# A change to a kernel

A Trainium2 kernel in Tile for eight cores. Each change is traced through the code before it is run; then its result is given, and at the end why.

## The inputs

From the reference program:

~~~python
D_MODEL = 1024
BATCH = 1
SEQ = 256
DEPTH = 2
N_A_LAYERS = DEPTH // 2
N_B_LAYERS = DEPTH - N_A_LAYERS
HEAD_DIM = 64
SB_HEADS = D_MODEL // HEAD_DIM
NSA_HEADS = D_MODEL // HEAD_DIM
NSA_KV_HEADS = 4
NSA_GROUP = NSA_HEADS // NSA_KV_HEADS
N_BRANCHES = 3
ROPE_DIMS = HEAD_DIM // 4
ROPE_THETA = 500000.0
D_FF = -(-8 * D_MODEL // (3 * 256)) * 256
Q_BLOCK = 128
SEL_Q_BLOCK = 64
CMP_BLOCK = 32
CMP_STRIDE = 16
CMP_HIDDEN = 4 * HEAD_DIM
SEL_BLOCK = 64
N_SEL = 8
N_LOCAL_SEL = 2
WINDOW = 512
EPS = 1e-6
NEG = -1e30
FORCE = 1e4
kernel_name = 'hybrid_stickbreak_nsa_yoco'
_drawn_inputs = setup_float32
def setup_float32(seed: int = 0) -> dict:
    key = jax.random.key(0)
    ks = jax.random.split(key, 22)
    f32 = jnp.float32
    def dense(k, shape):
        return jax.random.normal(k, shape, f32) * shape[-2] ** -0.5
    def gain(k, shape):
        return 1.0 + 0.02 * jax.random.normal(k, shape, f32)
    H, G, Dh = NSA_HEADS, NSA_KV_HEADS, HEAD_DIM
    return {
        'x': jax.random.normal(ks[0], (BATCH, SEQ, D_MODEL), f32),
        'ffn1_norm': gain(ks[1], (DEPTH, D_MODEL)),
        'ffn1_w_in': dense(ks[2], (DEPTH, D_MODEL, 2 * D_FF)),
        'ffn1_w_out': dense(ks[3], (DEPTH, D_FF, D_MODEL)),
        'mix_norm': gain(ks[4], (DEPTH, D_MODEL)),
        'ffn2_norm': gain(ks[5], (DEPTH, D_MODEL)),
        'ffn2_w_in': dense(ks[6], (DEPTH, D_MODEL, 2 * D_FF)),
        'ffn2_w_out': dense(ks[7], (DEPTH, D_FF, D_MODEL)),
        'sb_w_qkv': dense(ks[8], (N_A_LAYERS, D_MODEL, 3 * SB_HEADS * Dh)),
        'sb_w_out': dense(ks[9], (N_A_LAYERS, SB_HEADS * Dh, D_MODEL)),
        'kv_norm': gain(ks[10], (D_MODEL,)),
        'nsa_w_kv': dense(ks[11], (D_MODEL, 2 * N_BRANCHES * G * Dh)),
        'nsa_k_norm': gain(ks[12], (N_BRANCHES, Dh)),
        'cmp_pos_k': 0.1 * jax.random.normal(ks[13], (CMP_BLOCK, Dh), f32),
        'cmp_pos_v': 0.1 * jax.random.normal(ks[14], (CMP_BLOCK, Dh), f32),
        'cmp_k_w1': dense(ks[15], (CMP_BLOCK * Dh, CMP_HIDDEN)),
        'cmp_k_w2': dense(ks[16], (CMP_HIDDEN, Dh)),
        'cmp_v_w1': dense(ks[17], (CMP_BLOCK * Dh, CMP_HIDDEN)),
        'cmp_v_w2': dense(ks[18], (CMP_HIDDEN, Dh)),
        'nsa_w_in': dense(ks[19], (N_B_LAYERS, D_MODEL, H * Dh + N_BRANCHES * H)),
        'nsa_q_norm': gain(ks[20], (N_B_LAYERS, Dh)),
        'nsa_w_out': dense(ks[21], (N_B_LAYERS, H * Dh, D_MODEL)),
    }
def setup_float32(seed=0):
    import zlib
    import numpy as np
    out = dict(_drawn_inputs(seed))
    spreads = {}
    factors = {'ffn1_norm': 4.698,
     'mix_norm': 4.026,
     'ffn2_norm': 5.656,
     'kv_norm': 8.0,
     'nsa_k_norm': 8.0,
     'cmp_pos_k': 8.0,
     'cmp_pos_v': 23.049,
     'nsa_q_norm': 8.0}
    for name, (base, spread) in spreads.items():
        noise = np.random.default_rng([zlib.crc32(name.encode()), seed]).standard_normal(out[name].shape)
        drawn = base * np.exp(spread * noise) if base else spread * noise
        out[name] = __import__('jax').numpy.asarray(drawn.astype(out[name].dtype))
    for name, factor in factors.items():
        out[name] = (out[name] * factor).astype(out[name].dtype)
    return out
def setup_inputs():
    return {k: jnp.asarray(v).astype(jnp.bfloat16) for k, v in setup_float32(0).items()}
~~~

## The kernel

This version passes the check below. Parts that the changes do not touch are left out, as marked.

~~~python
import numpy as np
import concourse.bass as bass
from concourse import mybir
F32 = mybir.dt.float32
F16 = mybir.dt.float16
BF = mybir.dt.bfloat16
ALU = mybir.AluOpType
ACTF = mybir.ActivationFunctionType
AX = mybir.AxisListType
EPS = 1e-6
NEG = -1e30
T = 128
FF = 352
TRIES = 300
FILL = 0.75
def input_shard_spec():
    return {}
def _tables():
    inv = (np.float32(500000.0) ** (-np.arange(0, 16, 2, dtype=np.float32) / np.float32(16))).astype(np.float32)
    p = np.arange(128)
    tab = np.zeros((128, 242), np.float32)
    for i, pos in enumerate((p, p + 128, p * 16 + 31)):
        ang = pos.astype(np.float32)[:, None] * inv[None, :]
        c, s = np.cos(ang), np.sin(ang)
        tab[:, 64 * i:64 * i + 64] = 1.0
        tab[:, 64 * i:64 * i + 16] = np.concatenate([c, c], axis=1)
        tab[:, 192 + 16 * i:208 + 16 * i] = np.concatenate([-s, s], axis=1)
    tab[:, 240] = (p >= 31) * 0.5
    tab[:, 241] = 0.5
    msk = np.zeros((128, 128 * 2 + 32), np.float32)
    t = p[:, None]
    s = p[None, :]
    msk[:, 0:128] = np.where(s >= t, NEG, 0.0)
    msk[:, 128:256] = np.where(s > t, NEG, 0.0)
    c = np.arange(16)[None, :]
    for k in range(2):
        ok = (16 * c + 31 <= t + 128 * k) & (c < 15)
        msk[:, 256 + 16 * k:272 + 16 * k] = np.where(ok, 0.0, NEG)
    return tab, msk
class _PT:
    def __init__(self, make, shape, dt):
        self.make, self.shape, self.dt, self.tile = make, shape, dt, None
        self.users = 0
    @property
    def t(self):
        if self.tile is None:
            self.tile = self.make(self.shape, self.dt)
        return self.tile
class _Plan:
    LAT = {"PE": 195, "DVE": 130, "ACT": 140, "POOL": 75, "LINK": 500, "EXT": 0}
    def __init__(self):
        self.ops, self.lastw, self.readers = [], {}, {}
        self.ch = 0
    def op(self, eng, dur, fn, r=(), w=(), lead=0):
        i = len(self.ops)
        bank = lambda k: k[0] if isinstance(k, tuple) and isinstance(k[0], _PT) else k
        r, w = list(dict.fromkeys(map(bank, r))), list(dict.fromkeys(map(bank, w)))
        preds, banks = set(), set()
        for k in r:
            if k in self.lastw:
                preds.add(self.lastw[k])
            rd = self.readers.setdefault(k, [])
            if isinstance(k, _PT):
                preds.update(x for x in rd if self.ops[x]["eng"] != eng)
            rd.append(i)
        for k in w:
            if k in self.lastw:
                preds.add(self.lastw[k])
            preds.update(x for x in self.readers.get(k, ()) if x != i)
            self.lastw[k] = i
            self.readers[k] = []
        for k in tuple(r) + tuple(w):
            if isinstance(k, _PT):
                banks.add(k)
        for b in banks:
            b.users += 1
        self.ops.append(dict(eng=eng, dur=dur, fn=fn, preds=preds, banks=banks, lead=lead, ch=self.ch, w=[str(x)[-40:] for x in w]))
    def schedule(self, prio, nbanks, window):
        ops, succ = self.ops, self.succ
        n = len(ops)
# ... lines 81 to 86 left out
        def fits(o):
            new = sum(1 for b in o["banks"] if b not in live)
            return new == 0 or len(live) + new <= nbanks
# ... lines 90 to 165 left out
def kernel(tc, ins, outs):
    nc = tc.nc
    pe, dve, act, pool_e, sp = nc.tensor, nc.vector, nc.scalar, nc.gpsimd, nc.sync
# ... lines 169 to 174 left out
    G = [list(range(8))]
    from contextlib import ExitStack
    with ExitStack() as es:
        W = es.enter_context(tc.sbuf_pool(name="w", bufs=1))
        R = es.enter_context(tc.sbuf_pool(name="recv", bufs=1))
        PS = es.enter_context(tc.psum_pool(name="ps", bufs=8))
        plan = _Plan()
        op = plan.op
        def mkps(shape, dt):
            return PS.tile(shape, dt, name="ps", tag="ps")
        def ps(shape, dt=F32):
            return _PT(mkps, shape, dt)
        temps = {}
        def tmp(name, shape, dt):
            if name not in temps:
                temps[name] = W.tile(shape, dt, name=name)
            return temps[name]
        def D(n, k=1.04):
            return 70 + k * n
        def A(n, extra=0):
            return 55 + 0.84 * n + extra
        def M(passes, cols):
            return passes * max(30, cols * 0.515)
        es.enter_context(tc.manual_schedule())
        pid = sp.partition_id()
        pidv = dve.partition_id()
        clock = [2300.0]
        recording = [True]
        queue = []
        depth = [0]
        def load(eng, out, in_, tok=None, us=0.3):
            ins_ = eng.dma_start(out=out, in_=in_)
            if eng is sp:
                if depth[0]:
                    tc.add_manual_dep(ins_.ins, queue[-depth[0]].ins.name, mybir.DependencyInfo(mybir.DependencyClass.Sync, mybir.DependencyReason.DATA), reason="bounded load queue")
                queue.append(ins_)
            if eng is sp:
                clock[0] += 1000 * max(us, {0: 0.56, 2: 1.25, 3: 0.85, 4: 0.65, 6: 0.57}[depth[0]]) * 1.03
            if tok is not None and recording[0]:
                op("EXT:" + str(tok), clock[0] + 1700, None, w=[tok])
        wsrc = W.tile([128, 256], BF, name="wsrc")
        dve.memset(wsrc[:], 0.5)
        smalls = []
        def small(out, in_, tok=None, us=0):
            smalls.append(1)
            k = ("issue", len(smalls))
            op("POOL", 540, lambda: pool_e.dma_start(out=out, in_=in_), r=[("issue", len(smalls) - 1)], w=[k])
            if tok is not None:
                op("EXT:s" + str(tok), 6000, None, r=[k], w=[tok])
        xn_in = W.tile([128, 2, 1024], BF, name="xn_in")
        xsrc = ins["x"][0].rearrange("(c p) d -> p c d", p=128)
        id16 = W.tile([128, 128], F16, name="id16")
        idbf = W.tile([128, 128], BF, name="idbf")
        gA_rows = W.tile([8, 128], BF, name="gA_rows")
        gO_rows = W.tile([8, 128], BF, name="gO_rows")
        msk = W.tile([128, 288], BF, name="msk")
        tab = W.tile([128, 242], F32, name="tab")
        xo_in = W.tile([128, 2, 128], BF, name="xo_in")
        own = bass.ds(pid * 128, 128)
        dve.memset(gO_rows[:], 0.0)
        load(act, xn_in[:, 0, :], xsrc[:, 0, :], "x0", 0)
        load(act, idbf[:], msk_d[:, 288:416], "idbf", 0)
        load(act, gA_rows[:], ins["ffn1_norm"][0].rearrange("(k p) -> k p", p=128), "gA_rows", 0)
        load(act, id16[:], id16_d[:, :], "id16", 0)
        owna = bass.ds(pool_e.partition_id() * 128, 128)
        win, wout = {}, {}
        def load_in(L, name, l):
            t_ = W.tile([128, 8, 2 * FF], BF, name="win" + L, tag="win" + {"B1": "A0"}.get(L, L))
            src = ins[name][l].rearrange("(k p) f -> p k f", p=128)
            for j in range(2):
                for q in range(4):
                    load(sp, t_[:, 2 * q:2 * q + 2, j * FF:(j + 1) * FF], src[:, 2 * q:2 * q + 2, bass.ds(pid * FF + j * 2816, FF)],
                         ("win", L, j) if q == 3 else None, 0.6)
            win[L] = t_
        def load_out(L, name, l):
            t_ = W.tile([128, 3, 1024], BF, name="wout" + L, tag="wout" + {"B1": "A0"}.get(L, L))
            src = ins[name][l]
            for k in range(2):
                load(sp, t_[:, k, :], src[bass.ds(pid * FF + k * 128, 128), :], None, 0.8)
            load(sp, t_[0:96, 2, :], src[bass.ds(pid * FF + 256, 96), :], ("wout", L), 0.6)
            wout[L] = t_
        load_in("A0", "ffn1_w_in", 0)
        load(sp, xn_in[:, 1, :], xsrc[:, 1, :], "x1", 0.8)
        load_out("A0", "ffn1_w_out", 0)
        load(sp, xo_in[:], xsrc[:, :, own], "xo", 0.2)
        small(gO_rows[0:2, :], ins["ffn1_norm"][:, owna])
        small(gO_rows[2:4, :], ins["mix_norm"][:, owna])
        small(gO_rows[4:6, :], ins["ffn2_norm"][:, owna])
        small(gO_rows[6:7, :], ins["kv_norm"].rearrange("(o d) -> o d", o=1)[:, owna], "gO_rows")
        wqkv = W.tile([128, 8, 384], BF, name="wqkv")
        depth[0] = 6
        s_ = ins["sb_w_qkv"][0].rearrange("(k p) f -> p k f", p=128)
        for j in range(3):
            for q in range(2):
                load(sp, wqkv[:, 4 * q:4 * q + 4, j * 128:(j + 1) * 128], s_[:, 4 * q:4 * q + 4, bass.ds(pid * 128 + j * 1024, 128)],
                     ("wqkv", j) if q else None, 0.75)
        small(msk[:], msk_d[:, 0:288], "msk")
        wsbo = W.tile([128, 1024], BF, name="wsbo")
        load(sp, wsbo[:], ins["sb_w_out"][0][own, :], "wsbo", 0.8)
        load_in("B0", "ffn2_w_in", 0)
        load_out("B0", "ffn2_w_out", 0)
        depth[0] = 2
        load_in("A1", "ffn1_w_in", 1)
        load_out("A1", "ffn1_w_out", 1)
        depth[0] = 3
        wkv = W.tile([128, 8, 384], BF, name="wkv")
        s_ = ins["nsa_w_kv"].rearrange("(k p) f -> p k f", p=128)
        grp = (pid // 2) * 64
        for dst, src in ((0, 2), (1, 4), (2, 3), (3, 5), (4, 0), (5, 1)):
            load(sp, wkv[:, :, dst * 64:(dst + 1) * 64], s_[:, :, bass.ds(grp + src * 256, 64)], "wkv" if dst == 5 else None, 0.75)
        small(tab[:], tab_d[:, :], "tab", 0.4)
        gk = W.tile([128, 3, 64], BF, name="gk")
        small(gk[:], ins["nsa_k_norm"][:, :].partition_broadcast(128), "gk")
        gq = W.tile([128, 1, 64], BF, name="gq")
        small(gq[:], ins["nsa_q_norm"][:, :].partition_broadcast(128), "gq")
        w1, w2 = {}, {}
        posin = W.tile([32, 2, 2, 64], BF, name="posin")
        for i, s in enumerate("kv"):
            w1[s] = W.tile([128, 16, 256], BF, name="w1" + s)
            src = ins[f"cmp_{s}_w1"].rearrange("(j p) f -> p j f", p=128)
            for q in range(4):
                load(sp, w1[s][:, 4 * q:4 * q + 4, :], src[:, 4 * q:4 * q + 4, :], "w1" + s if q == 3 else None, 0.8)
            w2[s] = W.tile([128, 2, 64], BF, name="w2" + s)
            small(w2[s][:], ins[f"cmp_{s}_w2"].rearrange("(j p) f -> p j f", p=128), "w2" + s)
            small(posin[:, i, :, :], ins[f"cmp_pos_{s}"][:, :].unsqueeze(1).to_broadcast([32, 2, 64]), "pos" + s)
        wq = W.tile([128, 8, 134], BF, name="wq")
        wg = W.tile([128, 8, 48], BF, name="wg")
        s_ = ins["nsa_w_in"][0].rearrange("(k p) f -> p k f", p=128)
        for q in range(2):
            load(sp, wq[:, 4 * q:4 * q + 4, 0:128], s_[:, 4 * q:4 * q + 4, own], "wq" if q else None, 0.75)
        load(sp, wg[:], s_[:, :, 1024:1072], "wg", 0.6)
        wno = W.tile([128, 1024], BF, name="wno")
        load(sp, wno[:], ins["nsa_w_out"][0][own, :], "wno", 0.8)
        ones_bf = W.tile([128, 128], BF, name="ones_bf")
        dve.memset(ones_bf[:], 1.0 / 1024)
        ones_f = W.tile([128, 128], F32, name="ones_f")
        dve.memset(ones_f[:], 1.0)
        idf = W.tile([128, 128], F32, name="idf")
        nhalf = W.tile([128, 3], F32, name="nhalf")
        dve.memset(nhalf[:], -0.5)
        AGS = ["S", "B0", "A1", "K", "N", "B1", "F"]
        STG = ["A0", "S", "B0", "A1", "N", "B1"]
        hgx, a2a, ssx = {}, {}, {}
        for c in range(2):
            for L in AGS:
                hgx[L, c] = R.tile([128, 8, T], BF if L == "F" else F16, name=f"hgx{L}{c}")
            for L in STG:
                a2a[L, c] = R.tile([128, 8, T], F16, name=f"a2a{L}{c}")
            for L in ["S", "B0", "A1", "N", "B1"]:
                ssx[L, c] = R.tile([128, 8, 1], F32, name=f"ssx{L}{c}")
        allbufs = [t_[:] for d in (hgx, a2a, ssx) for t_ in d.values()]
        cc = es.enter_context(tc.collective(replica_groups=G, shared_outs=allbufs, sems=len(allbufs)))
        semit = iter(cc.sems)
        def bcast(dst, src, tsrc, tdst, us, **kw):
            def go():
                s = next(semit)
                inc = cc.remote_dma_broadcast_einops(dst, src(), remote_sem=s, **kw)
                cc.wait_inc(s, inc, acquire=[dst])
            op("POOL", 70, go, r=[tsrc], w=[("trig", tdst)])
            op("LINK", us, None, r=[("trig", tdst)], w=[tdst], lead=500)
        h = [W.tile([128, T], F32, name=f"h{c}") for c in range(2)]
        hn = [W.tile([128, T], F32, name=f"hnat{c}") for c in range(2)]
        hg = [W.tile([128, T], F32, name=f"hgo{c}") for c in range(2)]
        gA = W.tile([128, 8], F32, name="gA")
        gO = W.tile([128, 8], F32, name="gO")
        gO4 = W.tile([128, 8], F32, name="gO4")
        GI = {"A1": 1, "S": 2, "N": 3, "B0": 4, "B1": 5, "K": 6}
        NEXT = {"A0": "S", "S": "B0", "B0": "A1", "A1": "N", "N": "B1", "B1": "F"}
        pg = ps([128, 8], BF)
        op("PE", 60, lambda: pe.transpose(pg.t[:], gA_rows[:], idbf[0:8, 0:8]), r=["gA_rows", "idbf"], w=[(pg, 0)])
        op("ACT", 80, lambda: act.copy(out=gA[:], in_=pg.t[:]), r=[(pg, 0)], w=["gA"])
        op("DVE", 100, lambda: dve.tensor_copy(out=idf[:], in_=idbf[:]), r=["idbf"], w=["idf"])
        m2, rcol, prb = {}, {}, {}
        hA0 = [W.tile([128, 8, T], F16, name=f"hA0{c}") for c in range(2)]
        def a0_in(c):
            plan.ch = c
            pt = [ps([128, 4, T], BF), ps([128, 4, T], BF)]
            for q in range(2):
                def tr(q=q):
                    for k in range(4 * q, 4 * q + 4):
                        pe.transpose(pt[q].t[:, k % 4, :], xn_in[:, c, k * 128:(k + 1) * 128], idbf[:])
                op("PE", M(4, 105), tr, r=[f"x{c}", "idbf"], w=[(pt[q], 0)])
            op("DVE", D(512), lambda: dve.tensor_tensor(out=hA0[c][:, 0:4, :], in0=pt[0].t[:], in1=gA[:, 0:4].unsqueeze(2).to_broadcast([128, 4, T]), op=ALU.mult),
               r=[(pt[0], 0), "gA"], w=[("hA0", c, 0)])
            op("DVE", D(512), lambda: dve.tensor_tensor(out=hA0[c][:, 4:8, :], in0=pt[1].t[:], in1=gA[:, 4:8].unsqueeze(2).to_broadcast([128, 4, T]), op=ALU.mult),
               r=[(pt[1], 0), "gA"], w=[("hA0", c, 1)])
            junk = tmp(f"y{c}", [128, 8, T], F16)
            ms = tmp(f"msA0{c}", [128, 1], F32)
            m2["A0", c] = tmp(f"m2A0{c}", [128, 1], F32)
            op("ACT", A(1024, 90), lambda: act.activation(out=junk[:].rearrange("p k t -> p (k t)"), in_=xn_in[:, c, :], func=ACTF.Square, scale=1.0 / 32, accum_out=ms[:]), r=[f"x{c}"], w=[("ms", c)] + [("y", c, q) for q in range(2)])
            op("DVE", D(1), lambda: dve.tensor_scalar(out=m2["A0", c][:], in0=ms[:], scalar1=EPS, scalar2=None, op0=ALU.add), r=[("ms", c)], w=[("m2", "A0", c)])
        def setup2():
            pg2 = ps([128, 8], BF)
            op("PE", 60, lambda: pe.transpose(pg2.t[:], gO_rows[:], idbf[0:8, 0:8]), r=["gO_rows", "idbf"], w=[(pg2, 0)])
            op("ACT", 80, lambda: act.copy(out=gO[:], in_=pg2.t[:]), r=[(pg2, 0)], w=["gO"])
            op("ACT", 80, lambda: act.mul(out=gO4[:], in_=gO[:], mul=0.25), r=["gO"], w=["gO4"])
            for c in range(2):
                px = ps([128, T], BF)
                op("PE", 60, lambda c=c, px=px: pe.transpose(px.t[:], xo_in[:, c, :], idbf[:]), r=["xo", "idbf"], w=[(px, 0)])
                op("ACT", A(T), lambda c=c, px=px: act.copy(out=h[c][:], in_=px.t[:]), r=[(px, 0)], w=[("h", c)])
                set_hg("S", c)
        def set_hg(N, c):
            g = GI[N]
            op("ACT", A(T, 93), lambda: act.activation(out=hg[c][:], in_=h[c][:], func=ACTF.Copy, scale=gO[:, g:g + 1]), r=[("h", c), "gO"], w=[("hg", c)])
# ... lines 379 to 382 left out
        def rstd(L, c):
# ... lines 384 to 386 left out
            op("POOL", 520, lambda: pool_e.tensor_tensor(out=r[:], in0=m2[L, c][:], in1=nhalf[:, 0:1], op=ALU.pow), r=[("m2", L, c)], w=[("rc", L, c)])
            dg = tmp(f"dg{c}", [128, 128], F32)
            op("DVE", D(128), lambda: dve.tensor_scalar(out=dg[:], in0=idf[:], scalar1=r[:], scalar2=None, op0=ALU.mult), r=[("rc", L, c), "idf"], w=[("dg", c)])
# ... lines 390 to 394 left out
            return rb
        def ffn_in(L, c):
            plan.ch = c
            src = hA0[c] if L == "A0" else hgx[L, c]
            stok = [("hA0", c, 0), ("hA0", c, 1)] if L == "A0" else [("hgx", L, c)]
            rb = rstd(L, c)
            pp = [ps([128, 2, T]) for _ in range(3)]
            ab = tmp(f"ab{c}", [128, 3, 2, T], F16)
            th = tmp(f"th{c}", [128, 3, T], F16)
            s = tmp(f"s{c}", [128, 3, T], F16)
            hd = tmp(f"hd{c}", [128, 3, T], F16)
            for f in range(3):
                m = 128 if f < 2 else 96
                p_ = pp[f]
                for j in range(2):
                    def mm(f=f, j=j, m=m, p_=p_):
                        o = j * FF + f * 128
                        for k in range(8):
                            pe.matmul(p_.t[0:m, j, :], lhsT=win[L][:, k, o:o + m], rhs=src[:, k, :], start=k == 0, stop=k == 7)
                    op("PE", M(8, T), mm, r=stok + [("win", L, j)], w=[(p_, f, j)])
                op("DVE", D(2 * T), lambda f=f, m=m, p_=p_: dve.tensor_tensor(out=ab[0:m, f], in0=p_.t[0:m], in1=rb[0:m, :].unsqueeze(1).to_broadcast([m, 2, T]), op=ALU.mult),
                   r=[(p_, f, 0), (p_, f, 1), ("rb", c)], w=[("ab", c, f)])
                op("ACT", A(T), lambda f=f, m=m: act.activation(out=th[0:m, f], in_=ab[0:m, f, 0], func=ACTF.Tanh, scale=0.5), r=[("ab", c, f)], w=[("th", c, f)])
                op("DVE", D(T), lambda f=f, m=m: dve.scalar_tensor_tensor(out=s[0:m, f], in0=th[0:m, f], scalar=1.0, in1=ab[0:m, f, 0], op0=ALU.add, op1=ALU.mult),
                   r=[("th", c, f), ("ab", c, f)], w=[("s", c, f)])
                op("DVE", D(T, .52), lambda f=f, m=m: dve.tensor_tensor(out=hd[0:m, f], in0=s[0:m, f], in1=ab[0:m, f, 1], op=ALU.mult),
                   r=[("s", c, f), ("ab", c, f)], w=[("hd", c, f)])
            return hd
        def y_copy(L, c, y, py):
            for q in range(2):
                src = lambda q=q: py[q].t[:]
                if q == 1 or L not in ("S", "N"):
                    op("ACT", A(512), lambda q=q, src=src: act.copy(out=y[:, 4 * q:4 * q + 4, :], in_=src()), r=[(py[q], 0)], w=[("y", c, q)])
                else:
                    op("DVE", D(512), lambda q=q, src=src: dve.tensor_copy(out=y[:, 4 * q:4 * q + 4, :], in_=src()), r=[(py[q], 0)], w=[("y", c, q)])
            def go():
                s = next(semit)
                inc = cc.remote_dma_broadcast_einops(a2a[L, c][:], y[:], remote_sem=s, rearrange="R p S f -> S p R f")
                cc.wait_inc(s, inc, acquire=[a2a[L, c][:]])
            op("POOL", 70, go, r=[("y", c, q) for q in range(2)], w=[("trig", "a2a", L, c)])
            op("LINK", 730, None, r=[("trig", "a2a", L, c)] , w=[("a2a", L, c)], lead=500)
        def ffn_out(L, c, hd):
            plan.ch = c
            py = [ps([128, 4, T]), ps([128, 4, T])]
            hr = [("hd", c, f) for f in range(3)] + [("wout", L)]
            if L == "B1":
                for n in range(2):
                    def mm(n=n):
                        for f in range(3):
                            kk = 128 if f < 2 else 96
                            pe.matmul(py[n].t[:].rearrange("p m t -> p (m t)"), lhsT=hd[0:kk, f, :], rhs=wout[L][0:kk, f, n * 512:(n + 1) * 512], start=f == 0, stop=f == 2)
                    op("PE", M(3, 512), mm, r=hr, w=[(py[n], i) for i in range(4)])
            else:
                for m in range(8):
                    def mm(m=m):
                        for f in range(3):
                            kk = 128 if f < 2 else 96
                            pe.matmul(py[m // 4].t[:, m % 4, :], lhsT=wout[L][0:kk, f, m * 128:(m + 1) * 128], rhs=hd[0:kk, f, :], start=f == 0, stop=f == 2)
                    op("PE", M(3, T), mm, r=hr, w=[(py[m // 4], m % 4)])
            y_copy(L, c, tmp(f"y{c}", [128, 8, T], F16), py)
# ... lines 455 to 461 left out
        def upd(L, c):
            plan.ch = c
            N = NEXT[L]
            ffn = L[0] in "AB"
            al = 0.25 if ffn else 1.0
            pu = ps([128, T + 2])
            def sm():
                for k in range(8):
                    pe.matmul(pu.t[:, 0:T], lhsT=id16[:], rhs=a2a[L, c][:, k, :], start=k == 0, stop=k == 7)
            op("PE", M(8, T), sm, r=[("a2a", L, c), "id16"], w=[(pu, 0)])
            if N == "F":
                pay = tmp(f"payF{c}", [128, T], BF)
                op("DVE", D(T), lambda: dve.scalar_tensor_tensor(out=pay[:], in0=pu.t[:, 0:T], scalar=al, in1=hn[c][:], op0=ALU.mult, op1=ALU.add),
                   r=[(pu, 0), ("hn", c)], w=[("payF", c)])
                bcast(hgx["F", c][:], lambda: pay[:], ("payF", c), ("hgx", "F", c), 730, repeat="R p c -> S p R c")
                return
            g = GI[N]
            pay = tmp(f"pay{c}", [128, T], F16)
            op("DVE", D(T), lambda: dve.scalar_tensor_tensor(out=pay[:], in0=pu.t[:, 0:T], scalar=(gO4 if ffn else gO)[:, g:g + 1], in1=hg[c][:], op0=ALU.mult, op1=ALU.add),
               r=[(pu, 0), ("hg", c), "gO4"], w=[("pay", c)])
            bcast(hgx[N, c][:], lambda: pay[:], ("pay", c), ("hgx", N, c), 730, repeat="R p c -> S p R c")
            op("DVE", D(T), lambda: dve.scalar_tensor_tensor(out=h[c][:], in0=pu.t[:, 0:T], scalar=al, in1=h[c][:], op0=ALU.mult, op1=ALU.add),
               r=[(pu, 0), ("h", c)], w=[("h", c)])
            sq = tmp(f"sq{c}", [128, T], BF)
            op("ACT", A(T), lambda: act.activation(out=sq[:], in_=h[c][:], func=ACTF.Square), r=[("h", c)], w=[("sq", c)])
            op("PE", 40, lambda: pe.matmul(pu.t[:, T:T + 2], lhsT=sq[:], rhs=ones_bf[:, 0:2], start=True, stop=True), r=[("sq", c)], w=[(pu, 1)])
            ss = tmp(f"ss{c}", [128, 1], F32)
            op("ACT", A(1), lambda: act.activation(out=ss[:], in_=pu.t[:, T:T + 1], func=ACTF.Copy, bias=EPS / 8), r=[(pu, 1)], w=[("ss", c)])
            bcast(ssx[N, c][:], lambda: ss[:], ("ss", c), ("ssx", N, c), 20, repeat="R p c -> S p R c")
            if N == "A1":
                pk = tmp(f"pk{c}", [128, T], F16)
                op("ACT", A(T, 93), lambda: act.activation(out=pk[:], in_=h[c][:], func=ACTF.Copy, scale=gO[:, GI["K"]:GI["K"] + 1]), r=[("h", c), "gO"], w=[("pk", c)])
                bcast(hgx["K", c][:], lambda: pk[:], ("pk", c), ("hgx", "K", c), 730, repeat="R p c -> S p R c")
            NN = NEXT[N]
            if NN != "F":
                set_hg(NN, c)
            else:
                pn = ps([128, T])
                op("PE", M(4, T), lambda: pe.transpose(pn.t[:], h[c][:], idf[:]), r=[("h", c), "idf"], w=[(pn, 0)])
                op("ACT", A(T), lambda: act.copy(out=hn[c][:], in_=pn.t[:]), r=[(pn, 0)], w=[("hn", c)])
        skz = W.tile([128, 2, 256], F16, name="skz")
        dve.memset(skz[:], 0.0)
        svz = [W.tile([128, 2, 128], F16, name=f"svz{c}") for c in range(2)]
        for c in range(2):
            dve.memset(svz[c][:], 0.0)
        def sb(c):
            plan.ch = c
            S = (c + 1) * T
# ... lines 510 to 520 left out
            def mv():
                for k in range(8):
                    pe.matmul(pv.t[:], lhsT=src[:, k, :], rhs=wqkv[:, k, 256:384], start=k == 0, stop=k == 7)
# ... lines 524 to 527 left out
            op("DVE", D(1), lambda: dve.tensor_scalar(out=rh[:], in0=rc[:], scalar1=0.5, scalar2=None, op0=ALU.mult), r=[("rc", "S", c)], w=[("rh", c)])
            for hh in range(2):
                sl = slice(hh * 64, hh * 64 + 64)
                op("DVE", D(T), lambda hh=hh, sl=sl: dve.tensor_tensor(out=skz[sl, hh, c * T:(c + 1) * T], in0=pqk[1].t[sl, :], in1=rb[sl, :], op=ALU.mult),
                   r=[(pqk[1], 0), ("rb", c)], w=[("skz", c, hh)])
# ... lines 533 to 552 left out
                op("DVE", D(S, .55), lambda hh=hh: dve.tensor_scalar(out=p[:, hh, :], in0=e[:, hh, :], scalar1=-0.5, scalar2=0.5, op0=ALU.mult, op1=ALU.add), r=[("e", c, hh)], w=[("p", c, hh)])
                op("DVE", D(S, 2.1), lambda hh=hh: dve.tensor_tensor_scan(out=sx[:, hh, 0:S][:, ::-1], data0=p[:, hh, :][:, ::-1], data1=p[:, hh, :][:, ::-1], initial=1.0, op0=ALU.mult, op1=ALU.bypass),
                   r=[("p", c, hh)], w=[("sx", c, hh)])
                op("DVE", D(S), lambda hh=hh: dve.tensor_tensor(out=w[:, hh, :], in0=sx[:, hh, 1:S + 1], in1=sx[:, hh, 0:S], op=ALU.subtract), r=[("sx", c, hh)], w=[("w", c, hh)])
# ... lines 557 to 568 left out
        def setup_rope():
            def one(key, P, B, gain, ti, tok):
                rA[key] = W.tile([128, B, 64], F32, name=f"rA{key}")
                rB[key] = W.tile([128, B, 16], F32, name=f"rB{key}")
                cx = tab[0:P, 64 * ti:64 * ti + 64].unsqueeze(1).to_broadcast([P, B, 64])
                op("DVE", D(64 * B), lambda: dve.tensor_tensor(out=rA[key][0:P], in0=gain, in1=cx, op=ALU.mult), r=["tab", tok], w=[("rA", key)])
                for i in range(2):
                    sx_ = tab[0:P, 192 + 16 * ti + 8 * i:200 + 16 * ti + 8 * i].unsqueeze(1).to_broadcast([P, B, 8])
                    op("DVE", D(8 * B), lambda i=i, sx_=sx_: dve.tensor_tensor(out=rB[key][0:P, :, 8 * i:8 * i + 8], in0=gain[:, :, 8 - 8 * i:16 - 8 * i], in1=sx_, op=ALU.mult),
                       r=["tab", tok], w=[("rB", key, i)])
            for c in range(2):
                one(f"k{c}", 128, 2, gk[:, 1:3, :], c, "gk")
                one(f"q{c}", 128, 1, gq[:, 0:1, :], c, "gq")
            one("c", 16, 1, gk[0:16, 0:1, :], 2, "gk")
        def rope_pre(key, tk, P, B, src, stok, pc_name):
            ssq = tmp(f"ssq{pc_name}", [128, 3], F32)
            jk = tmp(f"jk{pc_name}", [128, 64], F16)
# ... lines 586 to 589 left out
            def bc(ap, n, B_):
                return ap if bb == B_ else ap.to_broadcast([P, B_, n])
            for b in range(B):
                op("ACT", A(64, 93), lambda b=b: act.activation(out=jk[0:P, :], in_=src()[:, b, :], func=ACTF.Square, scale=0.125, accum_out=ssq[0:P, 1 + b:2 + b]), r=[stok], w=[("ssq", tk, b)])
            op("DVE", D(64 * B), lambda: dve.tensor_tensor(out=un[0:P, 0:B, :], in0=src(), in1=bc(a_[0:P], 64, B), op=ALU.mult), r=[stok, ("rA", key)], w=[("un", tk)])
            for i in range(2):
                op("DVE", D(8 * B), lambda i=i: dve.tensor_tensor(out=tt[0:P, 0:B, 8 * i:8 * i + 8], in0=src()[:, :, 8 - 8 * i:16 - 8 * i], in1=bc(b_[0:P, :, 8 * i:8 * i + 8], 8, B), op=ALU.mult),
                   r=[stok, ("rB", key, i)], w=[("tt", tk, i)])
            op("DVE", D(16 * B), lambda: dve.tensor_tensor(out=un[0:P, 0:B, 0:16], in0=un[0:P, 0:B, 0:16], in1=tt[0:P, 0:B, :], op=ALU.add), r=[("tt", tk, 0), ("tt", tk, 1), ("un", tk)], w=[("un", tk)])
            return un, ssq
        nkz = W.tile([128, 2, 256], F16, name="nkz")
        dve.memset(nkz[:], 0.0)
        nvz = [W.tile([128, 2, 192], F16, name=f"nvz{c}") for c in range(2)]
        for c in range(2):
            dve.memset(nvz[c][:], 0.0)
        X2 = {s: W.tile([128, 32 + 256], F16, name="X2" + s) for s in "kv"}
        hcmp = {s: W.tile([128, 2, 16], F16, name="hcmp" + s) for s in "kv"}
# ... lines 607 to 609 left out
        cbias = {s: W.tile([128, 2], F32, name="cbias" + s) for s in "kv"}
        kcz = [W.tile([128, 16], F16, name=f"kcz{c}") for c in range(2)]
        vcz = [W.tile([16, 192], F16, name=f"vcz{c}") for c in range(2)]
        for c in range(2):
            dve.memset(kcz[c][:], 0.0)
            dve.memset(vcz[c][:], 0.0)
        def x2_write(s, src, stok, col, n, tok):
            op("ACT", A(n), lambda: act.copy(out=X2[s][0:64, col:col + n], in_=src()[0:64, :]), r=[stok], w=[("X2", s, 0, tok)])
            op("ACT", A(n), lambda: act.copy(out=X2[s][64:128, col - 1 if col else 0:col + n - 1], in_=src()[64:128, (0 if col else 1):]), r=[stok], w=[("X2", s, 1, tok)])
        def setup_pos():
            for i, s in enumerate("kv"):
                pp = ps([128, 32], BF)
                op("PE", 40, lambda i=i, pp=pp: pe.transpose(pp.t[:], posin[:, i, :, :].rearrange("p a b -> p (a b)"), idbf[0:32, 0:32]), r=["pos" + s, "idbf"], w=[(pp, 0)])
                x2_write(s, lambda pp=pp: pp.t[:], (pp, 0), 0, 32, "pos")
            op("DVE", D(48), lambda: dve.tensor_copy(out=wq[:, :, 128:134].rearrange("p k (b h) -> p k b h", b=3),
                                                     in_=wg[:].rearrange("p k (b h) -> p k b h", b=3)[:, :, :, bass.ds(pidv * 2, 2)]), r=["wg"], w=["wqg"])
        def kv(c):
            plan.ch = c
            src = hgx["K", c]
            pk = ps([128, 384])
            def mm():
                for k in range(8):
                    pe.matmul(pk.t[:], lhsT=src[:, k, :], rhs=wkv[:, k, :], start=k == 0, stop=k == 7)
            op("PE", M(8, 384), mm, r=[("hgx", "K", c), "wkv"], w=[(pk, 0)])
            rc = rcol["A1", c]
            rt = ("rc", "A1", c)
            kc = tmp(f"kc{c}", [128, 256], F32)
            op("ACT", A(128), lambda: act.copy(out=kc[:, 0:128], in_=pk.t[:, 0:128]), r=[(pk, 0)], w=[("kc", c, 0)])
            op("ACT", A(128), lambda: act.copy(out=kc[:, 128:256], in_=pk.t[:, 256:384]), r=[(pk, 0)], w=[("kc", c, 1)])
            un, ssq = rope_pre(f"k{c}", ("k", c), 128, 2, lambda: kc[:, 0:128].rearrange("p (b d) -> p b d", b=2), ("kc", c, 0), f"k{c}")
            ak = tmp(f"ak{c}", [128, 2], F32)
            op("DVE", D(2), lambda: dve.scalar_tensor_tensor(out=ssq[:, 1:3], in0=m2["A1", c][:].to_broadcast([128, 2]), scalar=EPS, in1=ssq[:, 1:3], op0=ALU.mult, op1=ALU.add),
               r=[("ssq", ("k", c), 0), ("ssq", ("k", c), 1), ("m2", "A1", c)], w=[("sse", "k", c)])
            op("POOL", 680, lambda: pool_e.tensor_tensor(out=ak[:], in0=ssq[:, 1:3], in1=nhalf[:, 0:2], op=ALU.pow), r=[("sse", "k", c)], w=[("ak", c)])
            op("ACT", A(128, 93), lambda: act.activation(out=nvz[c][:, :, 64:128], in_=pk.t[:, 128:256].rearrange("p (b d) -> p b d", b=2), func=ACTF.Copy, scale=rc[:]), r=[(pk, 0), rt], w=[("nvz", c)])
            cd = tmp(f"cd{c}", [128, 2, 2, 64], F16)
            op("DVE", D(256), lambda: dve.tensor_scalar(out=cd[:], in0=kc[:, 128:256].rearrange("p (b d) -> p b d", b=2).unsqueeze(2).to_broadcast([128, 2, 2, 64]),
                                                        scalar1=rc[:], scalar2=None, op0=ALU.mult), r=[("kc", c, 1), rt], w=[("cd", c)])
            kr = tmp(f"kr{c}", [128, 2, 64], F16)
            for b in range(2):
                op("DVE", D(64), lambda b=b: dve.tensor_scalar(out=kr[:, b, :], in0=un[:, b, :], scalar1=ak[:, b:b + 1], scalar2=None, op0=ALU.mult), r=[("un", ("k", c)), ("ak", c)], w=[("kr", c, b)])
            pt = ps([128, T], F16)
            ptc = ps([128, 2, T], F16)
            for i in range(2):
                op("PE", M(1, T), lambda i=i: pe.transpose(ptc.t[:, i, :], cd[:, i].rearrange("p a d -> p (a d)"), id16[:]), r=[("cd", c), "id16"], w=[(ptc, i)])
            op("PE", M(1, T), lambda: pe.transpose(pt.t[:], kr[:].rearrange("p b d -> p (b d)"), id16[:]), r=[("kr", c, 0), ("kr", c, 1), "id16"], w=[(pt, 0)])
            for i, s in enumerate("kv"):
                x2_write(s, lambda i=i: ptc.t[:, i, :], (ptc, i), 32 + c * T, T, c)
            op("DVE", D(T), lambda: dve.tensor_copy(out=nkz[0:64, 0, c * T:(c + 1) * T], in_=pt.t[0:64, :]), r=[(pt, 0)], w=[("nkz", c, 0)])
            op("DVE", D(T), lambda: dve.tensor_copy(out=nkz[64:128, 1, c * T:(c + 1) * T], in_=pt.t[64:128, :]), r=[(pt, 0)], w=[("nkz", c, 1)])
        def cmp(c):
            plan.ch = c
            st, n, o = (0, 9, 2) if c == 0 else (9 * 16, 8, 0)
            b0 = 0 if c == 0 else 7
            nb = 7 if c == 0 else 8
            nn = b0 + nb
            for s in "kv":
                ph = ps([128, 2, 16])
                xt = [("X2", s, i, k) for i in range(2) for k in (("pos", 0) if c == 0 else (0, 1))]
                for m in range(2):
                    def mm(s=s, m=m, ph=ph):
                        for j in range(16):
                            rhs = X2[s][:, st + 2 * j:st + 2 * j + 16 * (n - 1) + 1:16]
                            pe.matmul(ph.t[:, m, 0:n], lhsT=w1[s][:, j, m * 128:(m + 1) * 128], rhs=rhs, start=j == 0, stop=j == 15)
                    op("PE", M(16, 9), mm, r=xt + ["w1" + s], w=[(ph, m)])
                pht = [(ph, 0), (ph, 1)]
                if c == 0:
                    op("DVE", D(2), lambda s=s, ph=ph: dve.tensor_copy(out=cbias[s][:], in_=ph.t[:, :, 0]), r=pht, w=[("cb", s)])
                xh = tmp("xh" + s, [128, 2, 8], F32)
                th = tmp("cth" + s, [128, 2, 8], F32)
                for m in range(2):
                    op("DVE", D(8), lambda s=s, m=m, ph=ph, xh=xh: dve.tensor_scalar(out=xh[:, m, 0:nb], in0=ph.t[:, m, o:o + nb], scalar1=cbias[s][:, m:m + 1], scalar2=0.5, op0=ALU.add, op1=ALU.mult),
                       r=[(ph, m), ("cb", s)], w=[("xh", s, m)])
                op("ACT", A(16), lambda xh=xh, th=th: act.activation(out=th[:, :, 0:nb], in_=xh[:, :, 0:nb], func=ACTF.Tanh), r=[("xh", s, 0), ("xh", s, 1)], w=[("cth", s)])
                op("DVE", D(16), lambda s=s, xh=xh, th=th: dve.scalar_tensor_tensor(out=hcmp[s][:, :, b0:b0 + nb], in0=th[:, :, 0:nb], scalar=1.0, in1=xh[:, :, 0:nb], op0=ALU.add, op1=ALU.mult),
                   r=[("cth", s), ("xh", s, 0), ("xh", s, 1)], w=[("hcmp", s)])
            pcs = [ps([128, 64]), ps([128, 64])]
            for i, s in enumerate("kv"):
                def mm2(i=i, s=s):
                    for m in range(2):
                        pe.matmul(pcs[i].t[0:nn, :], lhsT=hcmp[s][:, m, 0:nn], rhs=w2[s][:, m, :], start=m == 0, stop=m == 1)
                op("PE", M(2, 64), mm2, r=[("hcmp", s), "w2" + s], w=[(pcs[i], 0)])
            op("ACT", A(64), lambda: act.copy(out=vcz[c][0:nn, 64:128], in_=pcs[1].t[0:nn, :]), r=[(pcs[1], 0)], w=[("vcz", c)])
            kcc = tmp("kcc", [16, 64], F32)
            op("ACT", A(64), lambda: act.copy(out=kcc[0:nn, :], in_=pcs[0].t[0:nn, :]), r=[(pcs[0], 0)], w=["kcc"])
            un, ssq = rope_pre("c", "c", nn, 1, lambda: kcc[0:nn, :].unsqueeze(1), "kcc", "c")
            ak = tmp("akc", [128, 1], F32)
            op("DVE", D(1), lambda: dve.tensor_scalar(out=ssq[0:nn, 1:2], in0=ssq[0:nn, 1:2], scalar1=EPS, scalar2=None, op0=ALU.add), r=[("ssq", "c", 0)], w=["ssec"])
            op("POOL", 520, lambda: pool_e.tensor_tensor(out=ak[0:nn], in0=ssq[0:nn, 1:2], in1=nhalf[0:nn, 0:1], op=ALU.pow), r=["ssec"], w=["akc"])
            kr = tmp("kcr", [16, 64], F16)
            op("DVE", D(64), lambda: dve.tensor_scalar(out=kr[0:nn, :], in0=un[0:nn, 0, :], scalar1=ak[0:nn, :], scalar2=None, op0=ALU.mult), r=[("un", "c"), "akc"], w=["kcr"])
            pt = ps([64, 16], F16)
            op("PE", 40, lambda: pe.transpose(pt.t[:, 0:nn], kr[0:nn, :], id16[0:nn, 0:nn]), r=["kcr", "id16"], w=[(pt, 0)])
            op("ACT", A(16), lambda: act.copy(out=kcz[c][0:64, 0:nn], in_=pt.t[:, 0:nn]), r=[(pt, 0)], w=[("kcz", c)])
        def nsa(c):
            plan.ch = c
            S = (c + 1) * T
# ... lines 707 to 755 left out
            for hh in range(2):
# ... lines 757 to 797 left out
                op("PE", M(hf + 1, T), oo, r=[("nwT", c, hh), ("nwTc", c, hh), ("vcz", c)] + [("nvz", x) for x in range(c + 1)], w=[(po, 0)])
            op("ACT", A(T), lambda: act.copy(out=oT[:], in_=po.t[:]), r=[(po, 0)], w=[("oT", c)])
            proj_out("N", c, wno, "wno", oT)
        def final(c):
            plan.ch = c
            op("SPO", 600, lambda: sp.dma_start(out=outs[0][0, c * T:(c + 1) * T, :], in_=hgx["F", c][:].rearrange("p k d -> p (k d)")), r=[("hgx", "F", c)], w=[("out", c)])
        plan.LAT = dict(plan.LAT, SPO=3000)
        a0_in(0)
        a0_in(1)
        hd0 = ffn_in("A0", 0)
        ffn_out("A0", 0, hd0)
        hd1 = ffn_in("A0", 1)
        ffn_out("A0", 1, hd1)
        def reload():
            recording[0] = False
            depth[0] = 3
            load_in("B1", "ffn2_w_in", 1)
            load_out("B1", "ffn2_w_out", 1)
        op("SPL", 100, reload, r=[("y", 1, q) for q in range(2)], w=["reload"])
        setup2()
        for c in range(2):
            upd("A0", c)
            sb(c)
        for c in range(2):
            upd("S", c)
            ffn_out("B0", c, ffn_in("B0", c))
        setup_rope()
        setup_pos()
        for c in range(2):
            upd("B0", c)
            ffn_out("A1", c, ffn_in("A1", c))
            kv(c)
        cmp(0)
        for c in range(2):
            if c == 1:
                cmp(1)
            upd("A1", c)
            nsa(c)
        for c in range(2):
            upd("N", c)
            ffn_out("B1", c, ffn_in("B1", c))
        for c in range(2):
            upd("B1", c)
            final(c)
        for e in {o["eng"] for o in plan.ops}:
            plan.LAT.setdefault(e, 0)
        warm = PS.tile([128, 256], F32, name="warm", tag="ps")
        def filler():
            pe.matmul(warm[:], lhsT=wsrc[:, 0:128], rhs=wsrc[:], start=True, stop=True)
        plan.emit(7, filler)
~~~

## The check

Each version is built for the chip and then run in the instruction-level simulator with its race detector on. The run must end, and the outputs must be finite and agree with the reference within bounds. A version can fail by a data race, a semaphore race, a deadlock, NaN or inf, wrong values, a read of memory that it has not written, or a refusal by the build. The simulator fills memory that was never written with NaN and refuses most reads of bytes that still belong to an earlier tile. Tile gives a tile its slot at its first write; tiles of one tag take their slots in the order in which the code first writes them, while other ready work may be reordered; a deadlock over slots is found when the kernel is built.

## Change 1, to the kernel above

~~~diff
--- before.py
+++ after.py
@@ -12,7 +12,7 @@
 T = 128
 FF = 352
 TRIES = 300
-FILL = 0.75
+FILL = 1.0
 def input_shard_spec():
     return {}
 def _tables():
@@ -47,7 +47,7 @@
             self.tile = self.make(self.shape, self.dt)
         return self.tile
 class _Plan:
-    LAT = {"PE": 195, "DVE": 130, "ACT": 140, "POOL": 75, "LINK": 500, "EXT": 0}
+    LAT = {"PE": 195, "DVE": 130, "ACT": 140, "POOL": 75, "LINK": 420, "EXT": 0}
     def __init__(self):
         self.ops, self.lastw, self.readers = [], {}, {}
         self.ch = 0
@@ -199,19 +199,30 @@
         pid = sp.partition_id()
         pidv = dve.partition_id()
         clock = [2300.0]
-        recording = [True]
-        queue = []
-        depth = [0]
+        hold = [False]
+        later, names = [], {}
         def load(eng, out, in_, tok=None, us=0.3):
-            ins_ = eng.dma_start(out=out, in_=in_)
+            if hold[0]:
+                later.append((out, in_, tok, us))
+                return
+            eng.dma_start(out=out() if callable(out) else out, in_=in_)
             if eng is sp:
-                if depth[0]:
-                    tc.add_manual_dep(ins_.ins, queue[-depth[0]].ins.name, mybir.DependencyInfo(mybir.DependencyClass.Sync, mybir.DependencyReason.DATA), reason="bounded load queue")
-                queue.append(ins_)
-            if eng is sp:
-                clock[0] += 1000 * max(us, {0: 0.56, 2: 1.25, 3: 0.85, 4: 0.65, 6: 0.57}[depth[0]]) * 1.03
-            if tok is not None and recording[0]:
+                clock[0] += 1000 * max(us, 0.56) * 1.03
+            if tok is not None:
                 op("EXT:" + str(tok), clock[0] + 1700, None, w=[tok])
+        issued = [0]
+        def release(k, gate, gtok):
+            for _ in range(k):
+                out, in_, tok, us = later.pop(0)
+                n = issued[0]
+                issued[0] += 1
+                def go(out=out, in_=in_):
+                    ins_ = sp.dma_start(out=out() if callable(out) else out, in_=in_)
+                    tc.add_manual_dep(ins_.ins, names[gate].ins.name, mybir.DependencyInfo(mybir.DependencyClass.Sync, mybir.DependencyReason.DATA), reason="load window")
+                op("SP", 100, go, r=[gtok, ("ldq", n - 1)], w=[("ldq", n)])
+                op("LINK", us * 1000, None, r=[("ldq", n)], w=[("ldd", n)], lead=1300)
+                if tok is not None:
+                    op("EXT:l" + str(n), 1400, None, r=[("ldd", n)], w=[tok])
         wsrc = W.tile([128, 256], BF, name="wsrc")
         dve.memset(wsrc[:], 0.5)
         smalls = []
@@ -238,21 +249,26 @@
         load(act, id16[:], id16_d[:, :], "id16", 0)
         owna = bass.ds(pool_e.partition_id() * 128, 128)
         win, wout = {}, {}
+        def wtile(L, kind):
+            d = win if kind == "win" else wout
+            if L not in d:
+                d[L] = W.tile([128, 8, 2 * FF] if kind == "win" else [128, 3, 1024], BF, name=kind + L, tag=kind + {"B1": "A0"}.get(L, L))
+            return d[L]
         def load_in(L, name, l):
-            t_ = W.tile([128, 8, 2 * FF], BF, name="win" + L, tag="win" + {"B1": "A0"}.get(L, L))
+            if L != "B1":
+                wtile(L, "win")
             src = ins[name][l].rearrange("(k p) f -> p k f", p=128)
             for j in range(2):
                 for q in range(4):
-                    load(sp, t_[:, 2 * q:2 * q + 2, j * FF:(j + 1) * FF], src[:, 2 * q:2 * q + 2, bass.ds(pid * FF + j * 2816, FF)],
-                         ("win", L, j) if q == 3 else None, 0.6)
-            win[L] = t_
+                    load(sp, lambda j=j, q=q: wtile(L, "win")[:, 2 * q:2 * q + 2, j * FF:(j + 1) * FF], src[:, 2 * q:2 * q + 2, bass.ds(pid * FF + j * 2816, FF)],
+                         ("win", L, j) if q == 3 else None, 0.55)
         def load_out(L, name, l):
-            t_ = W.tile([128, 3, 1024], BF, name="wout" + L, tag="wout" + {"B1": "A0"}.get(L, L))
+            if L != "B1":
+                wtile(L, "wout")
             src = ins[name][l]
             for k in range(2):
-                load(sp, t_[:, k, :], src[bass.ds(pid * FF + k * 128, 128), :], None, 0.8)
-            load(sp, t_[0:96, 2, :], src[bass.ds(pid * FF + 256, 96), :], ("wout", L), 0.6)
-            wout[L] = t_
+                load(sp, lambda k=k: wtile(L, "wout")[:, k, :], src[bass.ds(pid * FF + k * 128, 128), :], None, 0.8)
+            load(sp, lambda: wtile(L, "wout")[0:96, 2, :], src[bass.ds(pid * FF + 256, 96), :], ("wout", L), 0.6)
         load_in("A0", "ffn1_w_in", 0)
         load(sp, xn_in[:, 1, :], xsrc[:, 1, :], "x1", 0.8)
         load_out("A0", "ffn1_w_out", 0)
@@ -262,7 +278,6 @@
         small(gO_rows[4:6, :], ins["ffn2_norm"][:, owna])
         small(gO_rows[6:7, :], ins["kv_norm"].rearrange("(o d) -> o d", o=1)[:, owna], "gO_rows")
         wqkv = W.tile([128, 8, 384], BF, name="wqkv")
-        depth[0] = 6
         s_ = ins["sb_w_qkv"][0].rearrange("(k p) f -> p k f", p=128)
         for j in range(3):
             for q in range(2):
@@ -271,12 +286,11 @@
         small(msk[:], msk_d[:, 0:288], "msk")
         wsbo = W.tile([128, 1024], BF, name="wsbo")
         load(sp, wsbo[:], ins["sb_w_out"][0][own, :], "wsbo", 0.8)
+        hold[0] = True
         load_in("B0", "ffn2_w_in", 0)
         load_out("B0", "ffn2_w_out", 0)
-        depth[0] = 2
         load_in("A1", "ffn1_w_in", 1)
         load_out("A1", "ffn1_w_out", 1)
-        depth[0] = 3
         wkv = W.tile([128, 8, 384], BF, name="wkv")
         s_ = ins["nsa_w_kv"].rearrange("(k p) f -> p k f", p=128)
         grp = (pid // 2) * 64
@@ -300,11 +314,13 @@
         wq = W.tile([128, 8, 134], BF, name="wq")
         wg = W.tile([128, 8, 48], BF, name="wg")
         s_ = ins["nsa_w_in"][0].rearrange("(k p) f -> p k f", p=128)
+        load(sp, wg[:], s_[:, :, 1024:1072], "wg", 0.55)
         for q in range(2):
-            load(sp, wq[:, 4 * q:4 * q + 4, 0:128], s_[:, 4 * q:4 * q + 4, own], "wq" if q else None, 0.75)
-        load(sp, wg[:], s_[:, :, 1024:1072], "wg", 0.6)
+            load(sp, wq[:, 4 * q:4 * q + 4, 0:128], s_[:, 4 * q:4 * q + 4, own], "wq" if q else None, 0.73)
         wno = W.tile([128, 1024], BF, name="wno")
         load(sp, wno[:], ins["nsa_w_out"][0][own, :], "wno", 0.8)
+        load_in("B1", "ffn2_w_in", 1)
+        load_out("B1", "ffn2_w_out", 1)
         ones_bf = W.tile([128, 128], BF, name="ones_bf")
         dve.memset(ones_bf[:], 1.0 / 1024)
         ones_f = W.tile([128, 128], F32, name="ones_f")
@@ -331,7 +347,7 @@
                 inc = cc.remote_dma_broadcast_einops(dst, src(), remote_sem=s, **kw)
                 cc.wait_inc(s, inc, acquire=[dst])
             op("POOL", 70, go, r=[tsrc], w=[("trig", tdst)])
-            op("LINK", us, None, r=[("trig", tdst)], w=[tdst], lead=500)
+            op("LINK", us, None, r=[("trig", tdst)], w=[tdst], lead=450)
         h = [W.tile([128, T], F32, name=f"h{c}") for c in range(2)]
         hn = [W.tile([128, T], F32, name=f"hnat{c}") for c in range(2)]
         hg = [W.tile([128, T], F32, name=f"hgo{c}") for c in range(2)]
@@ -424,7 +440,7 @@
             for q in range(2):
                 src = lambda q=q: py[q].t[:]
                 if q == 1 or L not in ("S", "N"):
-                    op("ACT", A(512), lambda q=q, src=src: act.copy(out=y[:, 4 * q:4 * q + 4, :], in_=src()), r=[(py[q], 0)], w=[("y", c, q)])
+                    op("ACT", A(512), lambda q=q, src=src: names.__setitem__(("y", L, c), act.copy(out=y[:, 4 * q:4 * q + 4, :], in_=src())), r=[(py[q], 0)], w=[("y", c, q)])
                 else:
                     op("DVE", D(512), lambda q=q, src=src: dve.tensor_copy(out=y[:, 4 * q:4 * q + 4, :], in_=src()), r=[(py[q], 0)], w=[("y", c, q)])
             def go():
@@ -432,7 +448,7 @@
                 inc = cc.remote_dma_broadcast_einops(a2a[L, c][:], y[:], remote_sem=s, rearrange="R p S f -> S p R f")
                 cc.wait_inc(s, inc, acquire=[a2a[L, c][:]])
             op("POOL", 70, go, r=[("y", c, q) for q in range(2)], w=[("trig", "a2a", L, c)])
-            op("LINK", 730, None, r=[("trig", "a2a", L, c)] , w=[("a2a", L, c)], lead=500)
+            op("LINK", 730, None, r=[("trig", "a2a", L, c)] , w=[("a2a", L, c)], lead=450)
         def ffn_out(L, c, hd):
             plan.ch = c
             py = [ps([128, 4, T]), ps([128, 4, T])]
@@ -477,7 +493,7 @@
                 return
             g = GI[N]
             pay = tmp(f"pay{c}", [128, T], F16)
-            op("DVE", D(T), lambda: dve.scalar_tensor_tensor(out=pay[:], in0=pu.t[:, 0:T], scalar=(gO4 if ffn else gO)[:, g:g + 1], in1=hg[c][:], op0=ALU.mult, op1=ALU.add),
+            op("DVE", D(T), lambda: names.__setitem__(("pay", N, c), dve.scalar_tensor_tensor(out=pay[:], in0=pu.t[:, 0:T], scalar=(gO4 if ffn else gO)[:, g:g + 1], in1=hg[c][:], op0=ALU.mult, op1=ALU.add)),
                r=[(pu, 0), ("hg", c), "gO4"], w=[("pay", c)])
             bcast(hgx[N, c][:], lambda: pay[:], ("pay", c), ("hgx", N, c), 730, repeat="R p c -> S p R c")
             op("DVE", D(T), lambda: dve.scalar_tensor_tensor(out=h[c][:], in0=pu.t[:, 0:T], scalar=al, in1=h[c][:], op0=ALU.mult, op1=ALU.add),
@@ -806,39 +822,46 @@
         a0_in(1)
         hd0 = ffn_in("A0", 0)
         ffn_out("A0", 0, hd0)
+        release(8, ("y", "A0", 0), ("y", 0, 1))
         hd1 = ffn_in("A0", 1)
         ffn_out("A0", 1, hd1)
-        def reload():
-            recording[0] = False
-            depth[0] = 3
-            load_in("B1", "ffn2_w_in", 1)
-            load_out("B1", "ffn2_w_out", 1)
-        op("SPL", 100, reload, r=[("y", 1, q) for q in range(2)], w=["reload"])
         setup2()
-        for c in range(2):
-            upd("A0", c)
-            sb(c)
-        for c in range(2):
-            upd("S", c)
-            ffn_out("B0", c, ffn_in("B0", c))
+        upd("A0", 0)
+        sb(0)
+        upd("A0", 1)
+        release(11, ("pay", "S", 1), ("pay", 1))
+        sb(1)
         setup_rope()
         setup_pos()
-        for c in range(2):
-            upd("B0", c)
-            ffn_out("A1", c, ffn_in("A1", c))
-            kv(c)
+        upd("S", 0)
+        hd0 = ffn_in("B0", 0)
+        upd("S", 1)
+        release(9, ("pay", "B0", 1), ("pay", 1))
+        ffn_out("B0", 0, hd0)
+        release(3, ("y", "B0", 0), ("y", 0, 1))
+        ffn_out("B0", 1, ffn_in("B0", 1))
+        upd("B0", 0)
+        ffn_out("A1", 0, ffn_in("A1", 0))
+        upd("B0", 1)
+        release(5, ("pay", "A1", 1), ("pay", 1))
+        kv(0)
+        ffn_out("A1", 1, ffn_in("A1", 1))
+        release(3, ("y", "A1", 0), ("y", 0, 1))
+        kv(1)
         cmp(0)
-        for c in range(2):
-            if c == 1:
-                cmp(1)
-            upd("A1", c)
-            nsa(c)
+        upd("A1", 0)
+        nsa(0)
+        cmp(1)
+        upd("A1", 1)
+        release(12, ("pay", "N", 1), ("pay", 1))
+        nsa(1)
         for c in range(2):
             upd("N", c)
             ffn_out("B1", c, ffn_in("B1", c))
         for c in range(2):
             upd("B1", c)
             final(c)
+        assert not later
         for e in {o["eng"] for o in plan.ops}:
             plan.LAT.setdefault(e, 0)
         warm = PS.tile([128, 256], F32, name="warm", tag="ps")
~~~

### Trace

1. Hunks in order, without judgement.
- `FILL` 0.75 to 1.0 and `LINK` latency 500 to 420: planner numbers.
- `load`: drops `depth`, `queue` and the bounded-queue dependency; adds `hold`, `later`, `names` and `release(k, gate, gtok)`, which records ops on `"SP"`, `"LINK"` and `"EXT:l"`.
- `wtile` creates `win`/`wout` tiles; B1 keeps tag `A0` and is created late.
- `hold[0] = True` before the B0 loads; the later `sp` loads go into `later`.
- `wg` moves ahead of `wq`; the B1 loads join the list after `wno`.
- `lead` 500 to 450 in two places.
- `names` is set in `y_copy` (ACT copies) and in `upd` (`pay`).
- The main sequence is reordered, `reload` goes, seven `release` calls and `assert not later` come.

2. Do the releases empty the list? Held loads: B0 8+3, A1 8+3, `wkv` 6, `w1k` 4, `w1v` 4, `wg` 1, `wq` 2, `wno` 1, B1 8+3. That is 11+11+6+8+4+11 = 51. Releases: 8+11+9+3+5+3+12 = 51. `later.pop(0)` never meets an empty list and the assert holds.

3. What each release carries, first in first out:
- 8 after `ffn_out("A0", 0)`: the B0 `win`.
- 11 after `upd("A0", 1)`: B0 `wout` (3), A1 `win` (8).
- 9 after `upd("S", 1)`: A1 `wout` (3), `wkv` (6).
- 3 after `ffn_out("B0", 0)`: `w1k` q=0..2.
- 5 after `upd("B0", 1)`: `w1k` q=3, `w1v` q=0..3.
- 3 after `ffn_out("A1", 1)`: `wg`, `wq` q=0, `wq` q=1.
- 12 after `upd("A1", 1)`: `wno`, then the 11 of B1.

4. Do the gates exist when `go` runs? `NEXT` gives A0→S, S→B0, B0→A1, A1→N, so `names["pay","S",1]`, `["pay","B0",1]`, `["pay","A1",1]` and `["pay","N",1]` are set by the `upd` recorded just before each release. `go` reads token `("pay", 1)`, whose last writer at that point is that op. For `("y","A0",0)`, `("y","B0",0)` and `("y","A1",0)` the token is `("y", 0, 1)`, written by the q=1 ACT copy, which sets the name. Between `ffn_out("A1", 0)` and its release, chunk 1 writes only `("y", 1, q)`. The lookups succeed.

5. Is the order of the seven windows kept? Each `go` reads `("ldq", n - 1)` and writes `("ldq", n)`; n=0 reads `("ldq", -1)`, which has no writer and adds nothing. The chain runs 0 to 50. Lambdas bind `j`, `q`, `k` by default, and `L` is a parameter of `load_in`/`load_out`. Closed.

6. Does every reader of a held buffer get recorded after its token's writer? For a read of a plain token, `_Plan.op` draws an edge only where `if k in self.lastw`; a read recorded first gets no predecessor. The token of a held load is now written only by the `"EXT:l"` op inside `release`. Readers are taken one at a time.
- `("win","B0",j)`: written in the first release, read by `ffn_in("B0", 0)` later. Good.
- `("wout","B0")`: second release, ahead of `ffn_out("B0", 0)`. Good.
- `("win","A1",j)`: second release, ahead of `ffn_in("A1", 0)`. Good.
- `("wout","A1")` and `wkv`: third release, ahead of `ffn_out("A1", 0)` and `kv(0)`. Good.
- `w1k`, `w1v`: fourth and fifth, ahead of `cmp(0)`. Good.
- `wq`: sixth, ahead of `nsa(0)`. Good.
- B1 tokens: seventh, ahead of `ffn_in("B1", 0)`. Good.
- `wg` and `wno` remain.

7. `wg`. `setup_pos()` is recorded right after `sb(1)`, and its last op is `dve.tensor_copy(out=wq[:, :, 128:134]..., in_=wg[:]...)` with `r=["wg"], w=["wqg"]`. The load of `wg` is only in the sixth release, after `ffn_out("A1", 1, ...)`. At recording time `"wg"` is not in `lastw`, so the op's predecessor set is empty: it is ready from time zero. Before the change `load(sp, wg[:], ...)` issued directly and recorded `EXT:wg` ahead of `setup_pos`, which gave the edge.

8. Can something else push the copy behind the load? The `"EXT:l"` op for `wg` later writes `"wg"` and takes the copy as a predecessor through `readers`, so that edge runs from the reader to the EXT op, the opposite way. The `"SP"` op that issues the DMA names only `gtok` and `ldq` tokens and has no edge to the copy. That DMA waits for the q=1 ACT copy of `y` in A1 chunk 0, behind A0, stick-breaking, B0 and two collective rounds. `schedule` and `emit` are partly left out, so the exact slot is not visible; no printed edge makes the copy wait for the DMA, and DVE must idle in long link waits before then.

9. What happens to the emitted order? The plan emits under `tc.manual_schedule()`, and dependencies follow code order: the copy of `wg` comes first, and its DMA into `wg` follows as a write after a read. `wg` is a `W` tile with no other writer; `memset` touches none of it. The copy therefore reads bytes nobody has written, not a race against an ordered write.

10. `wno`. `nsa(0)` calls `proj_out("N", c, wno, "wno", oT)` before `release(12, ("pay","N",1), ...)` holds the `wno` load. `proj_out` is left out; if it reads its token as passed, chunk 0's product also has no edge to the load. In time it is met after the `wg` copy.

11. The remaining places. B1 tiles share tag `A0` and are first written in the seventh window, long after the A0 readers; `wtile` fills `win["B1"]` before any `mm` looks it up, through the EXT token. `setup_rope` uses `tab`, `gk`, `gq`, which `small` records early. No new buffer adds space.

12. Weighing: counts, gates and tags hold. The `wg` copy in `setup_pos` lost its only link to the load, and the first access met is a read of an unwritten tile; `wno` is a second case of the same kind. If the read were let through, NaN would reach the gate weights in `wq[:, :, 128:134]`, but the read itself comes first. The forecast is a read of never-written memory.

Verdict before the run: it reads memory that it has not written, or goes out of bounds (chance of passing: 4 in 100).

### Result

The version read memory that it had not written, or went out of bounds.

~~~text
concourse.bass_interp.WorkerFailure: Worker process crashed during simulation: 1 (exit code 1), 2 (exit code 1), 3 (exit code 1), 4 (exit code 1), 5 (exit code 1), 6 (exit code 1), 7 (exit code 1), 8 (exit code 1)
Worker 1 raised RuntimeError: Attempt to read data for sbuf tensor wg_163 (id: 32) accessed memory that's uninitialized
(The other workers' errors are in this exception's `raised`, and on stderr.)
~~~

## Trying a fix

Step 7 found it: the message's `wg_163` is the tile that `setup_pos()` copies without an edge to its held load. The repair records `setup_pos()` after that release, ahead of `nsa(0)`. Step 10's likely `wno` case is mended by moving one load between windows.

~~~diff
--- before.py
+++ after.py
@@ -833,5 +833,4 @@
         sb(1)
         setup_rope()
-        setup_pos()
         upd("S", 0)
         hd0 = ffn_in("B0", 0)
@@ -847,5 +846,6 @@
         kv(0)
         ffn_out("A1", 1, ffn_in("A1", 1))
-        release(3, ("y", "A1", 0), ("y", 0, 1))
+        release(4, ("y", "A1", 0), ("y", 0, 1))
+        setup_pos()
         kv(1)
         cmp(0)
@@ -854,5 +854,5 @@
         cmp(1)
         upd("A1", 1)
-        release(12, ("pay", "N", 1), ("pay", 1))
+        release(11, ("pay", "N", 1), ("pay", 1))
         nsa(1)
         for c in range(2):
~~~

The `wg` copy and the later `wno` reader now find their tokens in `lastw`. Counts become 8+11+9+3+5+4+11 = 51, so the assert holds. `cmp(0)` and `nsa(0)` still follow `setup_pos()`, whose X2 writes are disjoint from those of `kv`. The copy may hold DVE until its load lands, but that load's gates are emitted earlier, so no cycle is visible. Left-out planner lines and a hidden race remain the risk. Chance of passing: 86 in 100.

The patched version passed the check.

The run confirms that `setup_pos()` after the sixth release cures the read of `wg`; the patched version was not run on a chip. Nothing shows that moving `wno` was needed: its reader is in left-out `proj_out`, and no run tested that hunk alone. The patch records the position transposes later than they need, and ties `wno` to an earlier gate. Issuing the `wg` load before `hold[0] = True` would be another place.

## Why change 1 failed

The rule is in the code: for a plain token, `op` adds a predecessor to a read only where `if k in self.lastw`, so a reader recorded before the writer is not held. Before change 1, `load` issued this DMA and recorded its token ahead of `setup_pos`.

A chip would be harmed too (not run): the copy would put stale SBUF bytes into the gate columns, and the later DMA does not rewrite them.

The trace in hindsight. Steps 7 and 8 decided it: the read of `"wg"` recorded before any writer, and no printed edge holding the copy back. Step 9's emitted order rested on partly left-out `schedule` and `emit`; the message settles that the copy ran ahead of the load.

Step 7 says that `setup_pos()` is recorded right after `sb(1)`; `setup_rope()` stands between them, which changes nothing for `wg`. Step 8 is false where it counts "two collective rounds" before the `y` copy of A1 chunk 0: there are three, the exchange and broadcast after A0, after stick-breaking and after B0.

Step 10 is worded wrongly where it says that the twelve-load release "holds the `wno` load": `hold` captured that load far earlier, and `release(12, ...)` issues it. Its recording order is right.

Step 12 calls `wno` "a second case of the same kind", and no run bears that out. The message names only `wg`, and the patched version moved the recording of `setup_pos()` and the release of the `wno` load at once, so its pass does not show that `wno` failed. A missing edge allows an early read; it does not prove that the planner places one.

Step 2's count of 51 recounts correctly, and the patched version keeps it with 4 and 11 in place of 3 and 12.

To carry over. When a planner derives edges from recording order and a change defers the recording of loads, list every reader of each deferred token, setup helpers included, and check that it is recorded after the release that writes the token.
